# A change to a kernel

A Trainium2 kernel in Tile. Each change is traced through the code before it is run; then its result is given, and at the end why.

## The inputs

From the reference program:

~~~python
D_MODEL = 1024
BATCH = 1
SEQ = 1024
DEPTH = 2
DEC_BATCH = 8
DEC_SEQ = 16
PAST_LEN = 128
CHUNK = 64
N_MIXERS = 2
N_A_LAYERS = (DEPTH + 1) // 2
N_B_LAYERS = DEPTH // 2
CONV_WIDTH = 4
EPS = 1e-6
D_RNN = D_MODEL
LRU_BLOCKS = 4
LRU_BLOCK_W = D_RNN // LRU_BLOCKS
LRU_C = 8.0
SSD_EXPAND = 2
D_INNER = SSD_EXPAND * D_MODEL
SSD_HEAD_DIM = 64
SSD_HEADS = D_INNER // SSD_HEAD_DIM
SSD_GROUPS = 4
SSD_HPG = SSD_HEADS // SSD_GROUPS
SSD_STATE = 128
SSD_GN = SSD_GROUPS * SSD_STATE
SSD_CONV_DIM = D_INNER + 2 * SSD_GN
SSD_IN_DIM = D_INNER + SSD_CONV_DIM + SSD_HEADS
D_FF = -(-8 * D_MODEL // (3 * 256)) * 256
kernel_name = 'hybrid_rglru_ssd_stream_step'
~~~

The reference program's inputs, by name, type and shape:

~~~text
x_prompt: float32 [1, 1024, 1024]
x_sample: float32 [8, 16, 1024]
state_lru_conv: float32 [1, 8, 3, 1024]
state_lru_h: float32 [1, 8, 1024]
state_ssd_conv: float32 [1, 8, 3, 3072]
state_ssd: float32 [1, 8, 32, 64, 128]
norm_mix_pre: float32 [2, 1024]
norm_mix_post: float32 [2, 1024]
norm_ffn_pre: float32 [2, 1024]
norm_ffn_post: float32 [2, 1024]
lru_w_in: float32 [1, 1024, 2048]
lru_conv_w: float32 [1, 4, 1024]
lru_conv_b: float32 [1, 1024]
lru_w_r: float32 [1, 4, 256, 256]
lru_b_r: float32 [1, 4, 256]
lru_w_i: float32 [1, 4, 256, 256]
lru_b_i: float32 [1, 4, 256]
lru_lambda: float32 [1, 1024]
lru_w_out: float32 [1, 1024, 1024]
ssd_w_in: float32 [1, 1024, 5152]
ssd_conv_w: float32 [1, 4, 3072]
ssd_conv_b: float32 [1, 3072]
ssd_dt_bias: float32 [1, 32]
ssd_a_log: float32 [1, 32]
ssd_d: float32 [1, 32]
ssd_norm: float32 [1, 2048]
ssd_w_out: float32 [1, 2048, 1024]
ffn_w_gate: float32 [2, 1024, 2816]
ffn_w_up: float32 [2, 1024, 2816]
ffn_w_down: float32 [2, 2816, 1024]
~~~

## The kernel

This version passes the check below. Parts that the changes do not touch are left out, as marked.

~~~python
from contextlib import ExitStack
import numpy as np
import concourse.bass as bass
import concourse.tile as tile
from concourse import bass_utils, mybir
from concourse._compat import with_exitstack
F32 = mybir.dt.float32
F32R = mybir.dt.float32r
AF = mybir.ActivationFunctionType
ALU = mybir.AluOpType
P = 128
D = 1024
KD = 8
SEQ, NS, LS = 1024, 8, 16
T = SEQ + NS * LS
TB, NTB = 384, 3
NQ = SEQ + NS * (LS + 3)
NPAD = NQ + 3
QC = NQ // 3
SQ0 = SEQ + 3
RW = 1180
DFF = 2816
NFF = DFF // P
NGF = NFF // 2
DIN = 2048
NG, HPG, HD, NST = 4, 8, 64, 128
NH = NG * HPG
NT = T // P
NC = SEQ // P
EPS = 1e-6
MUL, ADD, SUB, MIN, MAX = ALU.mult, ALU.add, ALU.subtract, ALU.min, ALU.max
def plan():
    u = [("rec", 0), ("rec", 1), ("rec", 2), ("rec", 3), ("gate", 0), ("rec", 4), ("rec", 5), ("gate", 1),
         ("rec", 6), ("gate", 2), ("rec", 7), ("gbr", 0), ("gbr", 1), ("gate", 3)]
    u += [("gbr", m) for m in range(2, 8)]
    u += [("lout", m) for m in range(8)]
    def ffn(l):
        r = []
        for b in range(NGF):
            r += [("fg", l, 2 * b), ("fu", l, 2 * b)]
            if 1 <= b < NGF - 1:
                r += [("fd", l, b - 1, 0), ("fd", l, b - 1, 1)]
            r += [("fg", l, 2 * b + 1), ("fu", l, 2 * b + 1)]
        return r + [("fd", l, b, h) for b in (NGF - 2, NGF - 1) for h in range(2)]
    u += ffn(0)
    u += [("dt",)]
    for g in range(NG):
        u += [("B", g), ("C", g)] + [("x", g, t) for t in range(4)]
    u += [("z", g, t) for g in range(NG) for t in range(4)]
    u += [("sout", s, m) for s in range(2) for m in range(KD)]
    u += ffn(1)
    return u
def lay_unit(d, w):
    def mt(a, c0):
        return a[:, c0:c0 + P].reshape(KD, P, P).transpose(1, 0, 2).reshape(P, 1024)
    k = d[0]
    if k == "rec":
        return mt(w["lru_w_in"][0], D + d[1] * P)
    if k == "gbr":
        return mt(w["lru_w_in"][0], d[1] * P)
    if k == "gate":
        r = w["lru_w_r"][0, d[1]].reshape(2, P, 256).transpose(1, 0, 2)
        i = w["lru_w_i"][0, d[1]].reshape(2, P, 256).transpose(1, 0, 2)
# ... lines 64 to 89 left out
PV = {}
# ... lines 91 to 95 left out
NPV = _o
CS = {}
# ... lines 98 to 101 left out
NCS = _o
def fm(v):
    n = v.shape[0] // P
    return v.reshape(n, P, *v.shape[1:]).swapaxes(0, 1).reshape(P, -1)
# ... lines 106 to 108 left out
    xt = np.ascontiguousarray(x.T).reshape(KD, P, T)
    wu = np.stack([lay_unit(d, w) for d in plan()])
    pv = np.zeros((P, NPV), np.float32)
    def put(n, a):
        pv[:, PV[n][0]:PV[n][1]] = a
# ... lines 114 to 129 left out
    same = i[:, None] // LS == i[None, :] // LS
# ... lines 131 to 137 left out
IN_SHAPES = dict(xt=(KD, P, T), wu=(len(plan()), P, 1024), pv=(P, NPV), cs=(P, NCS), scs=(24, P, 24),
                 s0=(NG, NS, P, 512))
OUT_SHAPES = dict(yt=(KD, P, T), lco=(P, KD, 27), lho=(P, KD, 9), sco=(24, P, 27), sp=(NG, P, 512),
                  ss=(NG, NS, P, 512))
def lay_outputs(r):
    y = r["yt"].reshape(D, T).T
    lco = r["lco"].transpose(1, 0, 2).reshape(D, 9, 3).transpose(1, 2, 0)
    lho = r["lho"].transpose(1, 0, 2).reshape(D, 9).T
    sco = r["sco"].reshape(3072, 9, 3).transpose(1, 2, 0)
    sp = r["sp"].transpose(0, 2, 1).reshape(1, 1, NH, HD, NST)
    ss = r["ss"].transpose(1, 0, 3, 2).reshape(1, NS, NH, HD, NST)
    c = np.ascontiguousarray
    return (c(y[:SEQ].reshape(1, SEQ, D)), c(y[SEQ:].reshape(NS, LS, D)),
            c(lco[None, :1]), c(lho[None, :1]), c(sco[None, :1]), c(sp),
            c(lco[None, 1:]), c(lho[None, 1:]), c(sco[None, 1:]), c(ss))
def seg(tb):
    return tb * TB, TB if tb < 2 else SEQ - 2 * TB
class Trunk:
    def __init__(self, ctx, tc, i, o):
        self.tc, self.nc, self.i, self.o = tc, tc.nc, i, o
        self.cp = ctx.enter_context(tc.tile_pool(name="cp", bufs=1))
        self.wp = ctx.enter_context(tc.tile_pool(name="wp", bufs=4))
        self.ap = ctx.enter_context(tc.tile_pool(name="ap", bufs=3))
        self.rp = ctx.enter_context(tc.tile_pool(name="rp", bufs=17))
        self.tp = ctx.enter_context(tc.tile_pool(name="tp", bufs=4))
        self.sm = ctx.enter_context(tc.tile_pool(name="sm", bufs=2))
        self.pm = ctx.enter_context(tc.tile_pool(name="pm", bufs=4, space=bass.MemoryType.PSUM))
        self.px = ctx.enter_context(tc.tile_pool(name="px", bufs=4, space=bass.MemoryType.PSUM))
        self.dr = ctx.enter_context(tc.tile_pool(name="dr", bufs=1, space=bass.MemoryType.DRAM))
        self.units = plan()
        self.n_raw = self.n_prep = self.n_take = 0
# ... lines 169 to 172 left out
    def nm(self, s):
        self.uid += 1
        return f"{s}_{self.uid}"
    def get(self, pool, tag, n, dt, s, bufs=None):
        t = pool.tile([P, n], dt, tag=tag, name=self.nm(s), bufs=bufs)
        self.allocs.setdefault(tag, []).append(t.tensor.name)
        return t
    def fifo(self):
# ... lines 181 to 189 left out
        for names in self.allocs.values():
            names = sorted(names, key=first.get)
            for a, b in zip(names, names[1:]):
                for w in writers[b]:
                    self.tc.add_manual_dep(w, writers[a][0].name, info, reason="slot order")
    def row(self, dt=F32, s="row"):
        return self.get(self.rp, "row", RW, dt, s)
    def tmp(self, n=TB, dt=F32, s="tmp"):
        return self.get(self.tp, "tmp", n, dt, s)
    def psm(self):
        return self.get(self.pm, "mm", 512, F32, "mm")
    def psx(self):
        return self.get(self.px, "aux", 512, F32, "aux")
    def pair(self, s):
        t = self.get(self.ap, "big", 2 * KD * TB, F32R, s)
        return t[:, :KD * TB], t[:, KD * TB:]
    def ahead(self, raw=2, prep=2):
        nc = self.nc
        while self.n_raw < min(len(self.units), self.n_take + raw):
            t = self.get(self.wp, "wr", 1024, F32, "wr", 2)
            nc.sync.dma_start(t, self.i["wu"][self.n_raw])
            self.raws[self.n_raw] = t
            self.n_raw += 1
        while self.n_prep < min(len(self.units), self.n_take + prep):
            r = self.raws.pop(self.n_prep)
            h, l = self.get(self.wp, "wh", 1024, F32R, "wh"), self.get(self.wp, "wl", 1024, F32R, "wl")
            nc.scalar.copy(h, r)
            nc.vector.tensor_tensor(out=l, in0=r, in1=h.bitcast(F32), op=SUB)
            self.preps[self.n_prep] = (h, l)
            self.n_prep += 1
    def take(self, *want):
        assert self.units[self.n_take] == want, (self.units[self.n_take], want)
        self.n_take += 1
        self.ahead(raw=2, prep=1)
        return self.preps.pop(self.n_take - 1)
    def mm3(self, ps, wh, wl, rh, rl, first, last):
        mm = self.nc.tensor.matmul
        mm(ps, wh, rh, start=first, stop=False)
        mm(ps, wh, rl, start=False, stop=False)
        mm(ps, wl, rh, start=False, stop=last)
    def gemm(self, w, act, n=TB):
        ps = self.psm()
        (wh, wl), (rh, rl) = w, act
        for k in range(KD):
            self.mm3(ps[:, :n], wh[:, k * P:(k + 1) * P], wl[:, k * P:(k + 1) * P],
                     rh[:, k * TB:(k + 1) * TB], rl[:, k * TB:(k + 1) * TB], k == 0, k == KD - 1)
        return ps
    def sumsq(self, srcs):
        nc = self.nc
        s = self.tmp(s="ss")
        nc.scalar.activation(s, srcs[0], AF.Square)
        for a in srcs[1:]:
            q = self.tmp(s="sq")
            nc.scalar.activation(q, a, AF.Square)
            nc.vector.tensor_tensor(out=s, in0=s, in1=q, op=ADD)
        return s
    def rstd_bc(self, s, n):
        nc = self.nc
        ps = self.psx()
        for c in range(3):
            nc.tensor.matmul(ps[:, c:c + 1], s[:, c * P:(c + 1) * P], self.ones[:, 0:1], start=True, stop=True)
        r = self.get(self.sm, "rs", 8, F32, "rs", 4)
        nc.scalar.activation(r[:, 0:3], ps[:, 0:3], AF.Sqrt, bias=self.eps, scale=1.0 / n)
        nc.vector.reciprocal(r[:, 4:7], r[:, 0:3])
        dg = self.tmp(s="dg")
        for c in range(3):
            nc.vector.tensor_scalar(out=dg[:, c * P:(c + 1) * P], in0=self.ident, scalar1=r[:, 4 + c:5 + c],
                                    scalar2=None, op0=MUL)
        pb = self.psx()
        nc.tensor.matmul(pb[:, :TB], self.ones, dg, start=True, stop=True)
        return pb
    def split(self, tb, rows):
        nc = self.nc
        h, l = self.pair("yhl")
        for k in range(KD):
            d = slice(k * TB, (k + 1) * TB)
            src = rows[k][:, tb * TB:(tb + 1) * TB]
            nc.scalar.copy(h[:, d], src)
            nc.vector.tensor_tensor(out=l[:, d], in0=src, in1=h[:, d].bitcast(F32), op=SUB)
        return h, l
    def pre_norm(self, tb, rows, gi):
        nc = self.nc
        c = slice(tb * TB, (tb + 1) * TB)
        s = self.sumsq([r[:, c] for r in rows])
        pb = self.rstd_bc(s, D)
        h, l = self.pair("hn")
        for k in range(KD):
            d = slice(k * TB, (k + 1) * TB)
            t = self.tmp(s="hn")
            nc.vector.scalar_tensor_tensor(out=t, in0=rows[k][:, c], scalar=self.pv("g", gi * 8 + k), in1=pb[:, :TB],
                                           op0=MUL, op1=MUL)
            nc.scalar.copy(h[:, d], t)
            nc.vector.tensor_tensor(out=l[:, d], in0=t, in1=h[:, d].bitcast(F32), op=SUB)
        return h, l
    def boundary(self, tb, rows, xin, gpost, gpre, xout):
        nc = self.nc
        c = slice(tb * TB, (tb + 1) * TB)
        s = self.sumsq([r[:, c] for r in rows])
        pb = self.rstd_bc(s, D)
        for k in range(KD):
            xk = self.get(self.tp, "xk", TB, F32, "xk", 2)
            nc.sync.dma_start(xk, xin[k][:, c])
            r = rows[k][:, c]
            nc.vector.scalar_tensor_tensor(out=r, in0=r, scalar=self.pv("g", gpost * 8 + k), in1=pb[:, :TB],
                                           op0=MUL, op1=MUL)
            nc.gpsimd.tensor_tensor(out=r, in0=r, in1=xk, op=ADD)
            nc.sync.dma_start(xout[k][:, c], r)
        return self.pre_norm(tb, rows, gpre) if gpre is not None else None
    def pv(self, n, j, w=1):
        a = PV[n][0] + j
        return self.pvt[:, a:a + w]
    def cst(self, n):
        return self.cs[:, CS[n][0]:CS[n][1]]
    def evac_pad(self, ps, row, tb):
        nc = self.nc
        c0, n = seg(tb)
        nc.scalar.copy(row[:, 3 + c0:3 + c0 + n], ps[:, :n])
        if tb == 2:
            v = row[:, SQ0:SQ0 + 152].rearrange("p (b s) -> p b s", s=19)
            nc.scalar.copy(v[:, :, 3:19], ps[:, n:TB].rearrange("p (b s) -> p b s", s=LS))
    def pad_row(self, state):
        nc = self.nc
        row = self.row(s="pad")
        v = row[:, SQ0:SQ0 + 152].rearrange("p (b s) -> p b s", s=19)
        nc.gpsimd.memset(row[:, 0:3], 0.0)
        nc.gpsimd.tensor_copy(v[:, :, 0:3], state.rearrange("p (b s) -> p b s", s=3))
        return row
    def conv(self, row, out, cw, cb, cso):
        nc = self.nc
        v = row[:, SQ0:SQ0 + 152].rearrange("p (b s) -> p b s", s=19)
        nc.gpsimd.tensor_copy(cso[:, 0:3], row[:, SEQ:SEQ + 3])
        nc.gpsimd.tensor_copy(cso[:, 3:27].rearrange("p (b s) -> p b s", s=3), v[:, :, 16:19])
        nc.scalar.activation(out[:, :NQ], row[:, :NQ], AF.Identity, bias=cb, scale=cw[:, 0:1])
        for k in range(1, 4):
            nc.vector.scalar_tensor_tensor(out=out[:, :NQ], in0=row[:, k:k + NQ], scalar=cw[:, k:k + 1],
                                           in1=out[:, :NQ], op0=MUL, op1=ADD)
    def softplus(self, out, x, t1, t2, t3):
        nc = self.nc
        V = nc.vector
        nc.scalar.activation(t1, x, AF.Abs)
        nc.scalar.activation(t1, t1, AF.Exp, scale=-1.0)
        V.tensor_scalar(out=t2, in0=t1, scalar1=2.0, scalar2=None, op0=ADD)
        V.reciprocal(t2, t2)
        V.tensor_tensor(out=t1, in0=t1, in1=t2, op=MUL)
        V.tensor_tensor(out=t2, in0=t1, in1=t1, op=MUL)
        V.tensor_scalar(out=t3, in0=t2, scalar1=1.0 / 17, scalar2=None, op0=MUL)
        for n in (15, 13, 11, 9, 7, 5, 3):
            V.scalar_tensor_tensor(out=t3, in0=t3, scalar=1.0 / n, in1=t2, op0=ADD, op1=MUL)
        V.scalar_tensor_tensor(out=t3, in0=t3, scalar=1.0, in1=t1, op0=ADD, op1=MUL)
        V.tensor_scalar(out=t1, in0=x, scalar1=0.0, scalar2=None, op0=MAX)
        V.scalar_tensor_tensor(out=out, in0=t3, scalar=2.0, in1=t1, op0=MUL, op1=ADD)
    def lru(self, hn):
        nc = self.nc
        V, A, G = nc.vector, nc.scalar, nc.gpsimd
        lt = self.cp.tile([P, 48], F32, tag="lt", name="lt")
        nlam, spos, sneg = lt[:, 0:8], lt[:, 8:16], lt[:, 16:24]
        V.tensor_scalar(out=nlam, in0=self.pv("lam", 0, 8), scalar1=-1.0, scalar2=None, op0=MUL)
        self.softplus(spos, nlam, lt[:, 24:32], lt[:, 32:40], lt[:, 40:48])
        V.tensor_scalar(out=spos, in0=spos, scalar1=8.0, scalar2=None, op0=MUL)
        V.tensor_scalar(out=sneg, in0=spos, scalar1=-1.0, scalar2=None, op0=MUL)
        lco = self.cp.tile([P, KD * 27], F32, tag="lco", name="lco")
        lho = self.cp.tile([P, KD * 9], F32, tag="lho", name="lho")
        recs, xcs, xch, xcl = {}, {}, {}, {}
        def rec_tb(w, m, tb):
            if m not in recs:
                recs[m] = self.pad_row(self.pv("lcs", m * 24, 24))
            ps = self.gemm(w, hn[tb])
            self.evac_pad(ps, recs[m], tb)
            if tb == 2:
                xcs[m] = self.row(s="xc")
                self.conv(recs.pop(m), xcs[m], self.pv("lcw", m * 4, 4), self.pv("lcb", m), lco[:, m * 27:m * 27 + 27])
                xch[m], xcl[m] = self.row(F32R, "xch"), self.row(F32R, "xcl")
                A.copy(xch[m][:, :NQ], xcs[m][:, :NQ])
                V.tensor_tensor(out=xcl[m][:, :NQ], in0=xcs[m][:, :NQ], in1=xch[m][:, :NQ].bitcast(F32), op=SUB)
        def gate(w, k):
            wh, wl = w
            for j in range(2):
                m = 2 * k + j
                rt, it, at = self.row(s="r"), self.row(s="i"), self.row(s="a")
                for dst, o, b in ((rt, 0, "lbr"), (it, 256, "lbi")):
                    for c in range(3):
                        ps = self.psm()
                        cc = slice(c * QC, (c + 1) * QC)
                        for q in range(2):
                            ws = slice(q * 512 + o + j * P, q * 512 + o + (j + 1) * P)
                            self.mm3(ps[:, :QC], wh[:, ws], wl[:, ws], xch[2 * k + q][:, cc], xcl[2 * k + q][:, cc],
                                     q == 0, q == 1)
                        A.activation(dst[:, cc], ps[:, :QC], AF.Sigmoid, bias=self.pv(b, m))
                n = slice(0, NQ)
                A.activation(at[:, n], rt[:, n], AF.Exp, scale=sneg[:, m:m + 1])
                A.activation(rt[:, n], rt[:, n], AF.Tanh, scale=spos[:, m:m + 1])
                x = xcs[m]
                V.tensor_tensor(out=x[:, n], in0=x[:, n], in1=it[:, n], op=MUL)
                A.activation(it[:, n], at[:, n], AF.Square)
                V.scalar_tensor_tensor(out=rt[:, n], in0=it[:, n], scalar=1.0, in1=rt[:, n], op0=ADD, op1=MUL)
                A.activation(rt[:, n], rt[:, n], AF.Sqrt)
                V.tensor_tensor(out=x[:, n], in0=x[:, n], in1=rt[:, n], op=MUL)
                pa = at[:, SQ0 - 1:SQ0 + 151].rearrange("p (b s) -> p b s", s=19)[:, :, 0]
                px = x[:, SQ0 - 1:SQ0 + 151].rearrange("p (b s) -> p b s", s=19)[:, :, 0]
                G.memset(pa, 0.0)
                G.tensor_copy(px, self.pv("lh", m * 8, 8))
                V.tensor_tensor_scan(out=x[:, n], data0=at[:, n], data1=x[:, n], initial=0.0, op0=MUL, op1=ADD)
                vx = x[:, SQ0:SQ0 + 152].rearrange("p (b s) -> p b s", s=19)
                G.tensor_copy(lho[:, m * 9:m * 9 + 1], x[:, SEQ - 1:SEQ])
                G.tensor_copy(lho[:, m * 9 + 1:m * 9 + 9], vx[:, :, 15])
        def gbr_tb(w, m, tb):
            ps = self.gemm(w, hn[tb])
            t = self.tmp(s="gelu")
            A.activation(t, ps[:, :TB], AF.Gelu_apprx_tanh)
            c0, n = seg(tb)
            x = xcs[m]
            V.tensor_tensor(out=x[:, c0:c0 + n], in0=x[:, c0:c0 + n], in1=t[:, :n], op=MUL)
            if tb == 2:
                vx = x[:, SQ0:SQ0 + 152].rearrange("p (b s) -> p b s", s=19)[:, :, 0:LS]
                V.tensor_tensor(out=vx, in0=vx, in1=t[:, n:TB].rearrange("p (b s) -> p b s", s=LS), op=MUL)
        ws = [self.take("rec", m) for m in range(4)]
        for tb in range(NTB):
            for m in range(4):
                rec_tb(ws[m], m, tb)
        gate(self.take("gate", 0), 0)
        for ms, k in (((4, 5), 1), ((6,), 2), ((7,), None)):
            for m in ms:
                w = self.take("rec", m)
                for tb in range(NTB):
                    rec_tb(w, m, tb)
            if k is not None:
                gate(self.take("gate", k), k)
        nc.sync.dma_start(self.o["lco"].rearrange("p a b -> p (a b)"), lco)
        for m in (0, 1):
            w = self.take("gbr", m)
            for tb in range(NTB):
                gbr_tb(w, m, tb)
        gate(self.take("gate", 3), 3)
        nc.sync.dma_start(self.o["lho"].rearrange("p a b -> p (a b)"), lho)
        for m in (2, 3, 4, 5):
            w = self.take("gbr", m)
            for tb in range(NTB):
                gbr_tb(w, m, tb)
        ws = {m: self.take("gbr", m) for m in (6, 7)}
        gh = {}
        for tb in range(NTB):
# ... lines 431 to 446 left out
        mix = []
        res = []
        for half in range(2):
            ws = [self.take("lout", m) for m in range(4 * half, 4 * half + 4)]
            mix += [self.row(s="mix") for _ in range(4)]
            for tb in range(NTB):
                for j in range(4):
                    ps = self.gemm(ws[j], gh[tb])
                    A.copy(mix[4 * half + j][:, tb * TB:(tb + 1) * TB], ps[:, :TB])
                if half:
                    res.append(self.boundary(tb, mix, self.i["xt"], 1, 2, self.xs[0]))
        return res
    def ffn(self, l, hn, xin, xout, gpre):
        nc = self.nc
        V, A = nc.vector, nc.scalar
        acc = [None] * KD
        act = {}
        def up_tb(wg, wu, f, tb):
            if f not in act:
                act[f] = (self.row(F32R, "ah"), self.row(F32R, "al"))
            pg, pu = self.gemm(wg, hn[tb]), self.gemm(wu, hn[tb])
            t = self.tmp(s="silu")
            A.activation(t, pg[:, :TB], AF.Silu)
            V.tensor_tensor(out=t, in0=t, in1=pu[:, :TB], op=MUL)
            c = slice(tb * TB, (tb + 1) * TB)
            ah, al = act[f]
            A.copy(ah[:, c], t)
            V.tensor_tensor(out=al[:, c], in0=t, in1=ah[:, c].bitcast(F32), op=SUB)
        def down_tb(w, b, h, tb):
            wh, wl = w
            c = slice(tb * TB, (tb + 1) * TB)
            for m in range(4):
                ps = self.psm()
                for q in range(2):
                    ws = slice(q * 512 + m * P, q * 512 + (m + 1) * P)
                    ah, al = act[2 * b + q]
                    self.mm3(ps[:, :TB], wh[:, ws], wl[:, ws], ah[:, c], al[:, c], q == 0, q == 1)
                d = 4 * h + m
                if b == 0:
                    if tb == 0:
                        acc[d] = self.row(s="acc")
                    A.copy(acc[d][:, c], ps[:, :TB])
                else:
                    V.tensor_tensor(out=acc[d][:, c], in0=acc[d][:, c], in1=ps[:, :TB], op=ADD)
        for b in range(NGF):
            if b == 0:
                ws = [(self.take("fg", l, f), self.take("fu", l, f)) for f in range(2)]
                for tb in range(NTB):
                    for f in range(2):
                        up_tb(*ws[f], f, tb)
                continue
            w = self.take("fg", l, 2 * b), self.take("fu", l, 2 * b)
            for tb in range(NTB):
                up_tb(*w, 2 * b, tb)
            if b < NGF - 1:
                for h in range(2):
                    w = self.take("fd", l, b - 1, h)
                    for tb in range(NTB):
                        down_tb(w, b - 1, h, tb)
            w = self.take("fg", l, 2 * b + 1), self.take("fu", l, 2 * b + 1)
            for tb in range(NTB):
                up_tb(*w, 2 * b + 1, tb)
        last = [(b, h) for b in (NGF - 2, NGF - 1) for h in range(2)]
        ws = [self.take("fd", l, b, h) for b, h in last]
        res = []
        for tb in range(NTB):
            for w, (b, h) in zip(ws, last):
                down_tb(w, b, h, tb)
            res.append(self.boundary(tb, acc, xin, l * 4 + 3, gpre, xout))
        return res
    def dt_prep(self, w, hn):
        nc = self.nc
        V, A, G = nc.vector, nc.scalar, nc.gpsimd
        raw = self.row(s="dtr")
        for tb in range(NTB):
            ps = self.gemm(w, hn[tb])
            A.copy(raw[:NH, tb * TB:(tb + 1) * TB], ps[:NH, :TB])
        pt = self.psx()
        for c in range(NT):
            nc.tensor.transpose(pt[:, c * NH:(c + 1) * NH], raw[:NH, c * P:(c + 1) * P], self.ident[:NH, :NH])
        n = NT * NH
        q = self.row(s="dtq")
        dt, acs, dec, bd = (q[:, j * n:(j + 1) * n] for j in range(4))
        bds = self.cp.tile([P, NS * NH], F32, tag="bds", name="bds")
        r1 = self.row(s="dt1")
        t1, t2, t3, xr = (r1[:, j * n:(j + 1) * n] for j in range(4))
        V.tensor_tensor(out=xr.rearrange("p (c h) -> p c h", h=NH), in0=pt[:, :n].rearrange("p (c h) -> p c h", h=NH),
                        in1=self.pv("dtb", 0, NH).unsqueeze(1).to_broadcast([P, NT, NH]), op=ADD)
        self.softplus(dt, xr, t1, t2, t3)
        a = t2[:, :NH]
        A.activation(a, self.pv("alog", 0, NH), AF.Exp)
        dA = xr
        V.scalar_tensor_tensor(out=dA.rearrange("p (c h) -> p c h", h=NH), in0=dt.rearrange("p (c h) -> p c h", h=NH),
                               scalar=-1.0, in1=a.unsqueeze(1).to_broadcast([P, NT, NH]), op0=MUL, op1=MUL)
        k = NC * NH
        pa = self.psx()
        nc.tensor.matmul(pa[:, :k], self.cst("U"), dA[:, :k], start=True, stop=True)
        nc.tensor.matmul(pa[:, k:n], self.cst("Ub"), dA[:, k:n], start=True, stop=True)
        A.copy(acs, pa[:, :n])
        pb = self.psx()
        nc.tensor.matmul(pb[:, :k], self.ones, dA[:, :k], start=True, stop=True)
        nc.tensor.matmul(pb[:, k:n], self.cst("bones"), dA[:, k:n], start=True, stop=True)
        V.tensor_tensor(out=dec, in0=pb[:, :n], in1=acs, op=SUB)
        A.activation(dec, dec, AF.Exp)
        A.activation(bd[:, :k], pb[:, :k], AF.Exp)
        dm = t3[:, :NS * NH]
        for b in range(NS):
            V.tensor_scalar(out=dm[:, b * NH:(b + 1) * NH], in0=dA[:, k:n], scalar1=self.cst("sm")[:, b:b + 1],
                            scalar2=None, op0=MUL)
        pc = self.psx()
        nc.tensor.matmul(pc[:, :NS * NH], self.ones, dm, start=True, stop=True)
        A.activation(bds[:, :NS * NH], pc[:, :NS * NH], AF.Exp)
        aT = self.row(s="aT")
        for c in range(NT):
            if c % 4 == 0:
                pd = self.psx()
            nc.tensor.matmul(pd[:NH, (c % 4) * P:(c % 4 + 1) * P], dA[:, c * NH:(c + 1) * NH],
                             self.cst("U" if c < NC else "Ub"), start=True, stop=True)
            if c % 4 == 3 or c == NT - 1:
                c0 = c // 4 * 4
                A.copy(aT[:NH, c0 * P:(c + 1) * P], pd[:NH, :(c + 1 - c0) * P])
        nc.sync.dma_start(self.acd, aT[:NH, :T])
        return dt, acs, dec, bd, bds
    def core(self, g, q5):
        nc = self.nc
        V, A, G, M = nc.vector, nc.scalar, nc.gpsimd, nc.tensor
        dt, acs, dec, bd, bds = q5
        srow = self.row(s="S")
        for c in range(NT):
# ... lines 576 to 638 left out
            if not smp:
                pst = self.psx()
                M.matmul(pst, btok, xw, start=True, stop=True)
                if c == 0:
                    S = srow[:, 0:512]
                    A.copy(S, pst)
                else:
# ... lines 646 to 649 left out
                    S = S2
# ... lines 651 to 655 left out
                    V.tensor_scalar(out=bm, in0=btok, scalar1=self.cst("sm")[:, b:b + 1], scalar2=None, op0=MUL)
# ... lines 657 to 664 left out
    def ssd(self, hn, xin, xout):
        nc = self.nc
        V, A, G = nc.vector, nc.scalar, nc.gpsimd
        recs = {}
        def conv_tb(w, g, a, tb):
            mt = a * 4 + g if a == 4 else (20 + g if a == 5 else g * 4 + a)
            if (g, a) not in recs:
                st = self.get(self.sm, "cst", 24, F32, "cst", 4)
                nc.sync.dma_start(st, self.i["scs"][mt])
                recs[g, a] = self.pad_row(st)
            ps = self.gemm(w, hn[tb])
            r = recs[g, a]
            self.evac_pad(ps, r, tb)
            if tb == 2:
                xc = self.row(s="xc")
                co = self.get(self.sm, "cso", 27, F32, "cso", 4)
                self.conv(r, xc, self.pv("scw", mt * 4, 4), self.pv("scb", mt), co)
                nc.sync.dma_start(self.o["sco"][mt], co)
                A.activation(r[:, :SEQ], xc[:, :SEQ], AF.Silu)
                vx = xc[:, SQ0:SQ0 + 152].rearrange("p (b s) -> p b s", s=19)[:, :, 0:LS]
                A.activation(r[:, SEQ:T].rearrange("p (b s) -> p b s", s=LS), vx, AF.Silu)
                slot = {4: 0, 5: 1}.get(a, a + 2)
                nc.sync.dma_start(self.xbc[g][:, slot, :], r[:, :T])
                recs.pop((g, a))
        names = lambda g: [(("B", g), 4), (("C", g), 5)] + [(("x", g, t), t) for t in range(4)]
        q5 = self.dt_prep(self.take("dt"), hn)
        todo = [chunk for g in range(NG) for chunk in [self.core(g, q5)] * NT]
        credit = 0
        def advance(n, g_ready):
            nonlocal credit
            credit = min(credit + n, 3)
            while credit >= 1 and self.core_done < g_ready * NT:
                next(todo[self.core_done], None)
                self.core_done += 1
                credit -= 1
        for g in range(NG):
            us = names(g)
            if g == 0:
                ws = [(self.take(*n), a) for n, a in us[:3]]
                for tb in range(NTB):
                    for w, a in ws:
                        conv_tb(w, g, a, tb)
                us = us[3:]
            for n, a in us:
                w = self.take(*n)
                for tb in range(NTB):
                    conv_tb(w, g, a, tb)
                advance(1.5, g)
        for g in range(NG):
            ss = self.row(s="ssq")
            ys = []
            for t in range(4):
                advance(1.5, NG)
                w = self.take("z", g, t)
                y = self.row(s="y")
                ys.append(y)
                nc.sync.dma_start(y[:, :T], self.ysc[g][:, t, :])
                for tb in range(NTB):
                    c = slice(tb * TB, (tb + 1) * TB)
                    ps = self.gemm(w, hn[tb])
                    z = self.tmp(s="z")
                    A.activation(z, ps[:, :TB], AF.Silu)
                    V.tensor_tensor(out=y[:, c], in0=y[:, c], in1=z, op=MUL)
                    if t == 0:
                        A.activation(ss[:, c], y[:, c], AF.Square)
                    else:
                        q = self.tmp(s="ysq")
                        A.activation(q, y[:, c], AF.Square)
                        V.tensor_tensor(out=ss[:, c], in0=ss[:, c], in1=q, op=ADD)
            for tb in range(NTB):
                c = slice(tb * TB, (tb + 1) * TB)
                pb = self.rstd_bc(ss[:, c], 512)
                for t in range(4):
                    V.scalar_tensor_tensor(out=ys[t][:, c], in0=ys[t][:, c], scalar=self.pv("sng", g * 4 + t),
                                           in1=pb[:, :TB], op0=MUL, op1=MUL)
            for t in range(4):
                nc.sync.dma_start(self.ysc2[g][:, t, :], ys[t][:, :T])
        acc, res = [], []
        for s in range(2):
            yr = []
            for t in range(KD):
                r = self.row(s="yr")
                nc.sync.dma_start(r[:, :T], self.ysc2[2 * s + t // 4][:, t % 4, :])
                yr.append(r)
            yh = [self.split(tb, yr) for tb in range(NTB)]
            for half in range(2):
                ms = range(4 * half, 4 * half + 4)
                ws = [self.take("sout", s, m) for m in ms]
                for tb in range(NTB):
                    c = slice(tb * TB, (tb + 1) * TB)
                    for w, m in zip(ws, ms):
                        ps = self.gemm(w, yh[tb])
                        if s == 0:
                            if tb == 0:
                                acc.append(self.row(s="acc"))
                            A.copy(acc[m][:, c], ps[:, :TB])
                        else:
                            V.tensor_tensor(out=acc[m][:, c], in0=acc[m][:, c], in1=ps[:, :TB], op=ADD)
                    if s and half:
                        res.append(self.boundary(tb, acc, xin, 5, 6, xout))
        return res
    def run(self):
        nc = self.nc
        self.pvt = self.cp.tile([P, NPV], F32, tag="pv", name="pvt")
        self.cs = self.cp.tile([P, NCS], F32, tag="cs", name="cs")
        self.eps = self.cp.tile([P, 1], F32, tag="eps", name="eps")
        self.ident, self.ones = self.cst("ident"), self.cst("ones")
        nc.gpsimd.memset(self.eps, EPS)
        self.xs = [[self.dr.tile([P, T], F32, tag=f"xs{j}{k}", name=f"xs{j}{k}") for k in range(KD)]
                   for j in range(3)]
        self.xbc = [self.dr.tile([P, 6, T], F32, tag=f"xbc{g}", name=f"xbc{g}") for g in range(NG)]
        self.ysc = [self.dr.tile([P, 4, T], F32, tag=f"ysc{g}", name=f"ysc{g}") for g in range(NG)]
        self.ysc2 = [self.dr.tile([P, 4, T], F32, tag=f"ysd{g}", name=f"ysd{g}") for g in range(NG)]
        self.acd = self.dr.tile([NH, T], F32, tag="acd", name="acd")
        nc.sync.dma_start(self.cs, self.i["cs"])
        nc.sync.dma_start(self.pvt, self.i["pv"])
        xr = [self.row(s="x") for _ in range(KD)]
        for tb in range(NTB):
            c = slice(tb * TB, (tb + 1) * TB)
            for k in range(KD):
                nc.sync.dma_start(xr[k][:, c], self.i["xt"][k][:, c])
            if tb == 0:
                self.ahead()
        hn = [self.pre_norm(tb, xr, 0) for tb in range(NTB)]
        hn = self.lru(hn)
        hn = self.ffn(0, hn, self.xs[0], self.xs[1], 4)
        hn = self.ssd(hn, self.xs[1], self.xs[2])
        self.ffn(1, hn, self.xs[2], self.o["yt"], None)
        assert self.n_take == len(self.units)
        self.fifo()
@with_exitstack
def trunk_kernel(ctx: ExitStack, tc: tile.TileContext, ins: dict, outs: dict):
    Trunk(ctx, tc, ins, outs).run()
def kernel(**inputs):
    import concourse.bacc as bacc
    nc = bacc.Bacc("TRN2", target_bir_lowering=False, num_devices=1)
    arrays = lay_inputs(inputs)
    ins = {n: nc.dram_tensor(f"in_{n}", a.shape, F32, kind="ExternalInput").ap() for n, a in arrays.items()}
    outs = {n: nc.dram_tensor(f"out_{n}", s, F32, kind="ExternalOutput").ap() for n, s in OUT_SHAPES.items()}
    with tile.TileContext(nc) as tc:
        trunk_kernel(tc, ins, outs)
    r = bass_utils.run_bass_kernel_spmd(nc, [{f"in_{n}": a for n, a in arrays.items()}], core_ids=[0])
    return lay_outputs({n: np.asarray(r.results[0][f"out_{n}"]) for n in OUT_SHAPES})
~~~

## The check

Each version is built for the chip and then run in the instruction-level simulator with its race detector on. The run must end, and the outputs must be finite and agree with the reference within bounds. A version can fail by a data race, a semaphore race, a deadlock, NaN or inf, wrong values, a read of memory that it has not written, or a refusal by the build. The simulator fills memory that was never written with NaN and refuses most reads of bytes that still belong to an earlier tile. Tile gives a tile its slot at its first write; tiles of one tag take their slots in the order in which the code first writes them, while other ready work may be reordered; a deadlock over slots is found when the kernel is built.

## Change 1, to the kernel above

~~~diff
--- before.py
+++ after.py
@@ -38,10 +38,10 @@
         r = []
         for b in range(NGF):
             r += [("fg", l, 2 * b), ("fu", l, 2 * b)]
-            if 1 <= b < NGF - 1:
+            if b:
                 r += [("fd", l, b - 1, 0), ("fd", l, b - 1, 1)]
             r += [("fg", l, 2 * b + 1), ("fu", l, 2 * b + 1)]
-        return r + [("fd", l, b, h) for b in (NGF - 2, NGF - 1) for h in range(2)]
+        return r + [("fd", l, NGF - 1, h) for h in range(2)]
     u += ffn(0)
     u += [("dt",)]
     for g in range(NG):
@@ -159,7 +159,7 @@
         self.wp = ctx.enter_context(tc.tile_pool(name="wp", bufs=4))
         self.ap = ctx.enter_context(tc.tile_pool(name="ap", bufs=3))
         self.rp = ctx.enter_context(tc.tile_pool(name="rp", bufs=17))
-        self.tp = ctx.enter_context(tc.tile_pool(name="tp", bufs=4))
+        self.tp = ctx.enter_context(tc.tile_pool(name="tp", bufs=6))
         self.sm = ctx.enter_context(tc.tile_pool(name="sm", bufs=2))
         self.pm = ctx.enter_context(tc.tile_pool(name="pm", bufs=4, space=bass.MemoryType.PSUM))
         self.px = ctx.enter_context(tc.tile_pool(name="px", bufs=4, space=bass.MemoryType.PSUM))
@@ -234,6 +234,20 @@
             self.mm3(ps[:, :n], wh[:, k * P:(k + 1) * P], wl[:, k * P:(k + 1) * P],
                      rh[:, k * TB:(k + 1) * TB], rl[:, k * TB:(k + 1) * TB], k == 0, k == KD - 1)
         return ps
+    def split(self, tb, srcs, scale=None):
+        nc = self.nc
+        h, l = self.pair("hl")
+        for k in range(KD):
+            d = slice(k * TB, (k + 1) * TB)
+            if scale is None:
+                nc.scalar.copy(h[:, d], srcs[k])
+                nc.vector.tensor_tensor(out=l[:, d], in0=srcs[k], in1=h[:, d].bitcast(F32), op=SUB)
+            else:
+                g = self.pv("g", scale * 8 + k)
+                nc.scalar.activation(h[:, d], srcs[k], AF.Copy, scale=g)
+                nc.vector.scalar_tensor_tensor(out=l[:, d], in0=srcs[k], scalar=g, in1=h[:, d].bitcast(F32),
+                                               op0=MUL, op1=SUB)
+        return h, l
     def sumsq(self, srcs):
         nc = self.nc
         s = self.tmp(s="ss")
@@ -241,60 +255,63 @@
         for a in srcs[1:]:
             q = self.tmp(s="sq")
             nc.scalar.activation(q, a, AF.Square)
-            nc.vector.tensor_tensor(out=s, in0=s, in1=q, op=ADD)
+            nc.gpsimd.tensor_tensor(out=s, in0=s, in1=q, op=ADD)
         return s
     def rstd_bc(self, s, n):
         nc = self.nc
+        V = nc.vector
         ps = self.psx()
         for c in range(3):
             nc.tensor.matmul(ps[:, c:c + 1], s[:, c * P:(c + 1) * P], self.ones[:, 0:1], start=True, stop=True)
-        r = self.get(self.sm, "rs", 8, F32, "rs", 4)
-        nc.scalar.activation(r[:, 0:3], ps[:, 0:3], AF.Sqrt, bias=self.eps, scale=1.0 / n)
-        nc.vector.reciprocal(r[:, 4:7], r[:, 0:3])
+        r = self.get(self.sm, "rs", 16, F32, "rs", 2)
+        v, q, y, t = (r[:, 4 * j:4 * j + 3] for j in range(4))
+        V.tensor_scalar(out=v, in0=ps[:, 0:3], scalar1=1.0 / n, scalar2=EPS, op0=MUL, op1=ADD)
+        nc.scalar.activation(q, v, AF.Sqrt)
+        V.reciprocal(y, q)
+        V.tensor_tensor(out=t, in0=y, in1=y, op=MUL)
+        V.tensor_tensor(out=t, in0=t, in1=v, op=MUL)
+        V.tensor_scalar(out=t, in0=t, scalar1=-0.5, scalar2=1.5, op0=MUL, op1=ADD)
+        V.tensor_tensor(out=y, in0=y, in1=t, op=MUL)
         dg = self.tmp(s="dg")
         for c in range(3):
-            nc.vector.tensor_scalar(out=dg[:, c * P:(c + 1) * P], in0=self.ident, scalar1=r[:, 4 + c:5 + c],
-                                    scalar2=None, op0=MUL)
+            V.tensor_scalar(out=dg[:, c * P:(c + 1) * P], in0=self.ident, scalar1=y[:, c:c + 1],
+                            scalar2=None, op0=MUL)
         pb = self.psx()
         nc.tensor.matmul(pb[:, :TB], self.ones, dg, start=True, stop=True)
         return pb
-    def split(self, tb, rows):
-        nc = self.nc
-        h, l = self.pair("yhl")
+    def load_x(self, tb, src):
+        ts = []
+        for k0 in range(0, KD, 3):
+            r = self.row(s="x")
+            for k in range(k0, min(k0 + 3, KD)):
+                t = r[:, (k - k0) * TB:(k - k0 + 1) * TB]
+                self.nc.sync.dma_start(t, src[k][:, tb * TB:(tb + 1) * TB])
+                ts.append(t)
+        return ts
+    def pre(self, tb, srcs, gi):
+        if tb == 0:
+            self.rs = self.row(s="rstd")
+        hl = self.split(tb, srcs, gi)
+        pb = self.rstd_bc(self.sumsq(srcs), D)
+        self.nc.scalar.copy(self.rs[:, tb * TB:(tb + 1) * TB], pb[:, :TB])
+        return hl
+    def boundary(self, tb, rows, xin, gpost, gpre, xout):
+        nc = self.nc
+        c = slice(tb * TB, (tb + 1) * TB)
+        xt = self.load_x(tb, xin)
+        pb = self.rstd_bc(self.sumsq([r[:, c] for r in rows]), D)
         for k in range(KD):
-            d = slice(k * TB, (k + 1) * TB)
-            src = rows[k][:, tb * TB:(tb + 1) * TB]
-            nc.scalar.copy(h[:, d], src)
-            nc.vector.tensor_tensor(out=l[:, d], in0=src, in1=h[:, d].bitcast(F32), op=SUB)
-        return h, l
-    def pre_norm(self, tb, rows, gi):
-        nc = self.nc
-        c = slice(tb * TB, (tb + 1) * TB)
-        s = self.sumsq([r[:, c] for r in rows])
-        pb = self.rstd_bc(s, D)
-        h, l = self.pair("hn")
-        for k in range(KD):
-            d = slice(k * TB, (k + 1) * TB)
-            t = self.tmp(s="hn")
-            nc.vector.scalar_tensor_tensor(out=t, in0=rows[k][:, c], scalar=self.pv("g", gi * 8 + k), in1=pb[:, :TB],
-                                           op0=MUL, op1=MUL)
-            nc.scalar.copy(h[:, d], t)
-            nc.vector.tensor_tensor(out=l[:, d], in0=t, in1=h[:, d].bitcast(F32), op=SUB)
-        return h, l
-    def boundary(self, tb, rows, xin, gpost, gpre, xout):
-        nc = self.nc
-        c = slice(tb * TB, (tb + 1) * TB)
-        s = self.sumsq([r[:, c] for r in rows])
-        pb = self.rstd_bc(s, D)
-        for k in range(KD):
-            xk = self.get(self.tp, "xk", TB, F32, "xk", 2)
-            nc.sync.dma_start(xk, xin[k][:, c])
             r = rows[k][:, c]
             nc.vector.scalar_tensor_tensor(out=r, in0=r, scalar=self.pv("g", gpost * 8 + k), in1=pb[:, :TB],
                                            op0=MUL, op1=MUL)
-            nc.gpsimd.tensor_tensor(out=r, in0=r, in1=xk, op=ADD)
-            nc.sync.dma_start(xout[k][:, c], r)
-        return self.pre_norm(tb, rows, gpre) if gpre is not None else None
+            nc.vector.tensor_tensor(out=xt[k], in0=xt[k], in1=r, op=ADD)
+            nc.sync.dma_start(xout[k][:, c], xt[k])
+        return self.pre(tb, xt, gpre) if gpre is not None else None
+    def scaled(self, out, ps, tb, lo=0, hi=TB):
+        i, r = ps[:, lo:hi], self.rs[:ps.shape[0], tb * TB + lo:tb * TB + hi]
+        if len(out.shape) == 3:
+            i, r = (a.rearrange("p (b s) -> p b s", s=LS) for a in (i, r))
+        self.nc.vector.tensor_tensor(out=out, in0=i, in1=r, op=MUL)
     def pv(self, n, j, w=1):
         a = PV[n][0] + j
         return self.pvt[:, a:a + w]
@@ -303,10 +320,10 @@
     def evac_pad(self, ps, row, tb):
         nc = self.nc
         c0, n = seg(tb)
-        nc.scalar.copy(row[:, 3 + c0:3 + c0 + n], ps[:, :n])
+        self.scaled(row[:, 3 + c0:3 + c0 + n], ps, tb, 0, n)
         if tb == 2:
             v = row[:, SQ0:SQ0 + 152].rearrange("p (b s) -> p b s", s=19)
-            nc.scalar.copy(v[:, :, 3:19], ps[:, n:TB].rearrange("p (b s) -> p b s", s=LS))
+            self.scaled(v[:, :, 3:19], ps, tb, n, TB)
     def pad_row(self, state):
         nc = self.nc
         row = self.row(s="pad")
@@ -395,7 +412,8 @@
         def gbr_tb(w, m, tb):
             ps = self.gemm(w, hn[tb])
             t = self.tmp(s="gelu")
-            A.activation(t, ps[:, :TB], AF.Gelu_apprx_tanh)
+            self.scaled(t, ps, tb)
+            A.activation(t, t, AF.Gelu_apprx_tanh)
             c0, n = seg(tb)
             x = xcs[m]
             V.tensor_tensor(out=x[:, c0:c0 + n], in0=x[:, c0:c0 + n], in1=t[:, :n], op=MUL)
@@ -466,9 +484,11 @@
                 act[f] = (self.row(F32R, "ah"), self.row(F32R, "al"))
             pg, pu = self.gemm(wg, hn[tb]), self.gemm(wu, hn[tb])
             t = self.tmp(s="silu")
-            A.activation(t, pg[:, :TB], AF.Silu)
+            self.scaled(t, pg, tb)
+            A.activation(t, t, AF.Silu)
             V.tensor_tensor(out=t, in0=t, in1=pu[:, :TB], op=MUL)
             c = slice(tb * TB, (tb + 1) * TB)
+            V.tensor_tensor(out=t, in0=t, in1=self.rs[:, c], op=MUL)
             ah, al = act[f]
             A.copy(ah[:, c], t)
             V.tensor_tensor(out=al[:, c], in0=t, in1=ah[:, c].bitcast(F32), op=SUB)
@@ -498,21 +518,23 @@
             w = self.take("fg", l, 2 * b), self.take("fu", l, 2 * b)
             for tb in range(NTB):
                 up_tb(*w, 2 * b, tb)
+            for h in range(2):
+                wd = self.take("fd", l, b - 1, h)
+                for tb in range(NTB):
+                    down_tb(wd, b - 1, h, tb)
+            w = self.take("fg", l, 2 * b + 1), self.take("fu", l, 2 * b + 1)
             if b < NGF - 1:
+                for tb in range(NTB):
+                    up_tb(*w, 2 * b + 1, tb)
+        wd = [self.take("fd", l, NGF - 1, h) for h in range(2)]
+        res = []
+        for j in range(NTB + 1):
+            if j < NTB:
+                up_tb(*w, NFF - 1, j)
+            if j:
                 for h in range(2):
-                    w = self.take("fd", l, b - 1, h)
-                    for tb in range(NTB):
-                        down_tb(w, b - 1, h, tb)
-            w = self.take("fg", l, 2 * b + 1), self.take("fu", l, 2 * b + 1)
-            for tb in range(NTB):
-                up_tb(*w, 2 * b + 1, tb)
-        last = [(b, h) for b in (NGF - 2, NGF - 1) for h in range(2)]
-        ws = [self.take("fd", l, b, h) for b, h in last]
-        res = []
-        for tb in range(NTB):
-            for w, (b, h) in zip(ws, last):
-                down_tb(w, b, h, tb)
-            res.append(self.boundary(tb, acc, xin, l * 4 + 3, gpre, xout))
+                    down_tb(wd[h], NGF - 1, h, j - 1)
+                res.append(self.boundary(j - 1, acc, xin, l * 4 + 3, gpre, xout))
         return res
     def dt_prep(self, w, hn):
         nc = self.nc
@@ -520,7 +542,7 @@
         raw = self.row(s="dtr")
         for tb in range(NTB):
             ps = self.gemm(w, hn[tb])
-            A.copy(raw[:NH, tb * TB:(tb + 1) * TB], ps[:NH, :TB])
+            self.scaled(raw[:NH, tb * TB:(tb + 1) * TB], ps[:NH], tb)
         pt = self.psx()
         for c in range(NT):
             nc.tensor.transpose(pt[:, c * NH:(c + 1) * NH], raw[:NH, c * P:(c + 1) * P], self.ident[:NH, :NH])
@@ -723,7 +745,8 @@
                     c = slice(tb * TB, (tb + 1) * TB)
                     ps = self.gemm(w, hn[tb])
                     z = self.tmp(s="z")
-                    A.activation(z, ps[:, :TB], AF.Silu)
+                    self.scaled(z, ps, tb)
+                    A.activation(z, z, AF.Silu)
                     V.tensor_tensor(out=y[:, c], in0=y[:, c], in1=z, op=MUL)
                     if t == 0:
                         A.activation(ss[:, c], y[:, c], AF.Square)
@@ -746,7 +769,7 @@
                 r = self.row(s="yr")
                 nc.sync.dma_start(r[:, :T], self.ysc2[2 * s + t // 4][:, t % 4, :])
                 yr.append(r)
-            yh = [self.split(tb, yr) for tb in range(NTB)]
+            yh = [self.split(tb, [r[:, tb * TB:(tb + 1) * TB] for r in yr]) for tb in range(NTB)]
             for half in range(2):
                 ms = range(4 * half, 4 * half + 4)
                 ws = [self.take("sout", s, m) for m in ms]
@@ -767,9 +790,7 @@
         nc = self.nc
         self.pvt = self.cp.tile([P, NPV], F32, tag="pv", name="pvt")
         self.cs = self.cp.tile([P, NCS], F32, tag="cs", name="cs")
-        self.eps = self.cp.tile([P, 1], F32, tag="eps", name="eps")
         self.ident, self.ones = self.cst("ident"), self.cst("ones")
-        nc.gpsimd.memset(self.eps, EPS)
         self.xs = [[self.dr.tile([P, T], F32, tag=f"xs{j}{k}", name=f"xs{j}{k}") for k in range(KD)]
                    for j in range(3)]
         self.xbc = [self.dr.tile([P, 6, T], F32, tag=f"xbc{g}", name=f"xbc{g}") for g in range(NG)]
@@ -778,14 +799,12 @@
         self.acd = self.dr.tile([NH, T], F32, tag="acd", name="acd")
         nc.sync.dma_start(self.cs, self.i["cs"])
         nc.sync.dma_start(self.pvt, self.i["pv"])
-        xr = [self.row(s="x") for _ in range(KD)]
+        xt = []
         for tb in range(NTB):
-            c = slice(tb * TB, (tb + 1) * TB)
-            for k in range(KD):
-                nc.sync.dma_start(xr[k][:, c], self.i["xt"][k][:, c])
+            xt.append(self.load_x(tb, self.i["xt"]))
             if tb == 0:
                 self.ahead()
-        hn = [self.pre_norm(tb, xr, 0) for tb in range(NTB)]
+        hn = [self.pre(tb, xt[tb], 0) for tb in range(NTB)]
         hn = self.lru(hn)
         hn = self.ffn(0, hn, self.xs[0], self.xs[1], 4)
         hn = self.ssd(hn, self.xs[1], self.xs[2])
~~~

### Trace

1. The diff, its main hunks:
   - `plan().ffn`: the `fd` units of block NGF-2 move into the loop, leaving two at the end.
   - `tp` goes from 4 to 6 buffers, and tag `xk` disappears.
   - A new `split(tb, srcs, scale)` makes a pair of tag `big` from the unnormalised input times g.
   - `sumsq` adds on gpsimd. `rstd_bc` uses `rs` of 16 columns with 2 buffers and a Newton step.
   - `load_x` packs three 384-column blocks into one `row` tile.
   - `pre` writes a new `row` tile, `self.rs`. `boundary` adds into the x tiles and calls `pre`.
   - `scaled` multiplies PSUM by `self.rs`. It is used in `evac_pad`, `gbr_tb`, `up_tb`, `dt_prep` and the z loop.
   - The end of `ffn` interleaves `up_tb(j)` with `down_tb(j-1)` and `boundary(j-1)`.
   - In `run`, `eps` is removed and the x loads go through `load_x`.

2. Unit order. For b=0 the code takes fg0, fu0, fg1, fu1, and the plan lists the same. For b=1 it takes fg2, fu2, fd(0,0), fd(0,1), fg3, fu3. For b=10 it takes fg20, fu20, fd(9,0), fd(9,1), fg21, fu21. Then come fd(10,0) and fd(10,1), which matches the plan. The assertion in `take` holds.

3. Space. Before, `tmp` had 4 and `xk` 2 slots of 1536 bytes; now `tmp` has 6 slots, the same bytes. `rs` was 8×4 bytes×4 slots = 128, and is now 16×4×2 = 128. `eps` goes away. There is no growth.

4. New operands.
   - The gpsimd ADD in `sumsq` works on SBUF tiles `s` and `q`, which come from `tmp`, so it touches no PSUM.
   - `scaled` runs on vector with one PSUM input `ps` and one SBUF input `self.rs`, so the limit of one PSUM tensor input (the Trainium skill, PSUM — Partial Sum Buffer) is kept.
   - In `rstd_bc`, v, q, y and t are columns 0:3, 4:7, 8:11 and 12:15. Each is written before it is read.
   - `load_x` uses 3×384 = 1152 columns of RW = 1180, in 3 rows per tb.

5. Arithmetic. The rstd factor depends only on the token, which is a column of the gemm output, so it commutes with the matmul. In `up_tb`, silu(pg·rs)·pu·rs is right. In `dt_prep`, `ps[:NH]` gives `self.rs[:32, ...]`, and the shapes agree. The algebra closes.

6. Row slots, since `rp` has `bufs=17` and `self.rs` is a new long-lived tenant. How long does it live in `lru`? `pre(0)` first writes it, and the last reader there is `self.scaled(t, ps, tb)` in `gbr_tb`, for m up to 7, after every gate. It therefore holds one slot through all rec and gate work.

7. Start of `lru`. The x rows are 9 and rs is the tenth. The four pad rows make 14, which fits. The x rows are freed by `pre`, which needs none of the later rows. The convolutions of m=0..3 each add xc, xch and xcl and free a pad. After them the live rows are rs 1 + xc 4 + xch/xcl 8 = 13.

8. Gate 0 adds rt, it and at, making 16. They are freed after the scan, so j=1 can follow. After gate 0, xch/xcl of 0 and 1 are released. The live rows are rs 1 + xc0..3 (4) + xch/xcl of 2, 3 (4) = 9.

9. rec 4: pad makes 10, and xc, xch, xcl make 13. The pad is released, leaving 12. rec 5: pad makes 13, the three others 16, and the release leaves 15. Listed: rs; xc0..xc5 (6); xch and xcl of 2, 3, 4, 5 (8). The sum is 15.

10. Gate 1 (m=2, j=0) asks for rt, it and at, which needs 18 rows against 17. rt takes slot 16 and it takes slot 17. at is first written by `A.activation(at[:, n], rt[:, n], AF.Exp, ...)` and needs a free slot. Can any of the 17 be released without at?
    - rt is read by that very activation and again by Tanh, Sqrt and the product.
    - it is rewritten from `at` by `A.activation(it[:, n], at[:, n], AF.Square)`.
    - xch/xcl of 2 and 3 are read again for j=1. Those sums are drained into the rt and it rows of j=1, which come after at in the order of first writes. There are 12 groups against 4 `mm` slots, so the matmuls cannot all finish ahead.
    - xch/xcl of 4 and 5 are read by gate 2, whose own output rows are later still.
    - xc0 and xc1 are read by `gbr_tb` of units taken after gate 1. xc2 and xc3 wait for gate 1 itself, and xc4 and xc5 for gate 2.
    - rs is read by `evac_pad` for rec 6 and rec 7, and then by `gbr_tb`.

11. Could the gbr work for m=0 and 1 run early and free rows? Its weights come from the `wh` tag with 4 buffers, in order after gate 1, rec 6, gate 2 and rec 7. rec 6 evacuates into a pad row that follows at in the `row` order. Even with the gbr sums done, rs is still wanted by rec 6 and by later gbr units. xc0 and xc1 are also still wanted as gated values; the later lines that consume them are left out. Weights for gbr 0 need slots passed on through rec 6 and gate 2, which are stuck. This route is closed.

12. Could xc4, xch4 and the like take their slots later than at? Tiles of one tag are first written in the code's order, and rec 4 and rec 5 are coded before `gate(self.take("gate", 1), 1)`. They come first. For comparison, the earlier version had no rs, so the count here was 14 + 3 = 17, exactly `bufs`. The added resident row is the one too many. The deadlock is independent of schedule.

13. Remaining: the end of `ffn(0)`. At j=1, `boundary(0, ...)` with gpre=4 calls `pre(0)`, which sets `self.rs = self.row(s="rstd")` and writes columns 0:384 only. At j=2, `up_tb(*w, 21, 2)` reads `self.rs[:, 768:1152]` of that new tile. Those columns are written only in `boundary(2)`, at j=3. This reads another tile's leftover bytes and would be refused in simulation.

14. Rows at that point: acc 8, act 4, old rs 1, x 3 and new rs 1 make 17, which fits. In the ffn body at b=1, rs 1, act 4 + 2, acc 8 and act 2 make 17, which fits.

15. Other left-out parts (fifo, part of lru after the gates, core) are not needed. Two faults stand. The read of unwritten rs columns in `ffn(0)` would show only when the program runs. The row slots at gate 1 run out while the kernel is being scheduled, on every order, and that comes first. The forecast is a slot deadlock found at build.

Verdict before the run: it deadlocks (chance of passing: 2 in 100).

### Result

The version deadlocked.

~~~text
DeadlockException: Deadlock detected!
Tile cst_1291_10889 (needed by I-10890, InstDMACopy from kernel.py::695) is waiting for a slot of tag 'cst' of pool 'sm' (bufs=4); all of that tag's slots are held by cst_1257_10493, cst_1260_10524, cst_1263_10555, cst_1281_10787.
Tile wh_188_1455 (needed by I-1457, InstTensorCopy from kernel.py::216) is waiting for a slot of tag 'wh' of pool 'wp' (bufs=4); all of that tag's slots are held by wh_126_993, wh_136_1092, wh_157_1224, wh_167_1323.
Tile wr_197_1553 (needed by I-1554, InstDMACopy from kernel.py::210) is waiting for a slot of tag 'wr' of pool 'wp' (bufs=2); all of that tag's slots are held by wr_166_1321, wr_187_1453.
Tile a_140_1098 (needed by I-1147, InstActivation from kernel.py::396) is waiting for a slot of tag 'row' of pool 'rp' (bufs=17); all of that tag's slots are held by i_139_1097, r_138_1096, rstd_16_167, xc_122_980, xc_132_1079, xc_79_635, xc_83_673, xc_87_711, xc_91_749, xch_123_987, xch_133_1086, xch_88_718, xch_92_756, xcl_124_988, xcl_134_1087, xcl_89_719, xcl_93_757.
Tile mm_154_1194 (needed by I-1195, InstMatmult from kernel.py::227) is waiting for a slot of tag 'mm' of pool 'pm' (bufs=4); all of that tag's slots are held by mm_150_1162, mm_151_1170, mm_152_1178, mm_153_1186.
If the tiles on a line above must be live at the same time, raise bufs= for their tag or give some of them another tag.
  line 823, in kernel: with tile.TileContext(nc) as tc:
~~~

## Trying a fix

Steps 10 and 13 found both faults. The line for a_140_1098 lists 17 holders of `row`: rstd_16_167, six xc, eight xch/xcl, r_138_1096 and i_139_1097. A repair must do without the `a` row at gate 1 and keep old rs columns readable until `up_tb` has used them.

~~~diff
--- before.py
+++ after.py
@@ -290,6 +290,4 @@
         return ts
     def pre(self, tb, srcs, gi):
-        if tb == 0:
-            self.rs = self.row(s="rstd")
         hl = self.split(tb, srcs, gi)
         pb = self.rstd_bc(self.sumsq(srcs), D)
@@ -383,5 +381,5 @@
             for j in range(2):
                 m = 2 * k + j
-                rt, it, at = self.row(s="r"), self.row(s="i"), self.row(s="a")
+                rt, it = self.row(s="r"), self.row(s="i")
                 for dst, o, b in ((rt, 0, "lbr"), (it, 256, "lbi")):
                     for c in range(3):
@@ -394,10 +392,15 @@
                         A.activation(dst[:, cc], ps[:, :QC], AF.Sigmoid, bias=self.pv(b, m))
                 n = slice(0, NQ)
+                x = xcs[m]
+                V.tensor_tensor(out=x[:, n], in0=x[:, n], in1=it[:, n], op=MUL)
+                at = it
                 A.activation(at[:, n], rt[:, n], AF.Exp, scale=sneg[:, m:m + 1])
                 A.activation(rt[:, n], rt[:, n], AF.Tanh, scale=spos[:, m:m + 1])
-                x = xcs[m]
-                V.tensor_tensor(out=x[:, n], in0=x[:, n], in1=it[:, n], op=MUL)
-                A.activation(it[:, n], at[:, n], AF.Square)
-                V.scalar_tensor_tensor(out=rt[:, n], in0=it[:, n], scalar=1.0, in1=rt[:, n], op0=ADD, op1=MUL)
+                for c in range(3):
+                    cc = slice(c * QC, (c + 1) * QC)
+                    sq = self.psx()
+                    A.activation(sq[:, :QC], at[:, cc], AF.Square)
+                    V.scalar_tensor_tensor(out=rt[:, cc], in0=sq[:, :QC], scalar=1.0, in1=rt[:, cc],
+                                           op0=ADD, op1=MUL)
                 A.activation(rt[:, n], rt[:, n], AF.Sqrt)
                 V.tensor_tensor(out=x[:, n], in0=x[:, n], in1=rt[:, n], op=MUL)
@@ -805,4 +808,5 @@
             if tb == 0:
                 self.ahead()
+        self.rs = self.row(s="rstd")
         hn = [self.pre(tb, xt[tb], 0) for tb in range(NTB)]
         hn = self.lru(hn)
~~~

Gate 1 now needs 15 + 2 = 17 rows. The square passes through `aux` in three pieces of 392 columns, so SBUF does not grow. One `rs` tile, rewritten block by block after its readers, removes the unwritten read. It stays live through `sout`, where 8 `yr`, 8 `acc` and `rs` also make 17. The main risk is the row demand of the left-out part of `core`, which the first deadlock may have hidden; a pass is more likely than not. Chance of passing: 72 in 100.

The patched version passed the check.

The run confirms a build without deadlock and outputs within bounds, on the simulator and not on a chip. No run tested the two repairs, in the gate and of `self.rs`, apart. "A repair must do without the `a` row" is too strong: fewer live `xc` and `xch`/`xcl` rows would also do. The patch cures both faults. It gives up overlap: `AF.Exp` now waits for the product that reads `it`, and one `row` slot stays with `rs`.

## Why change 1 failed

The deciding rule is from the check's text: a tile takes a slot of its tag at its first write, in the code's order, and waits if all are held. Before the change, the absence of an rstd row kept the peak at exactly 17.

The second fault has its own rule: a new tile carries none of the old tile's values. Rebinding `self.rs` at block 0 sends later readers of other blocks to columns not yet written. Before the change nothing read a stored rstd, since `pre_norm` put the factor into `h` and `l`.

On a chip. The build stops while the instructions are being ordered, so no program exists and nothing reaches a chip.

The trace in hindsight. The forecast was right, by the real cause. Step 10 decided it, on the count of 15 from step 9.

Step 10 is off in one number: "There are 12 groups against 4 `mm` slots". The sums at issue are those of j = 1, two destinations times three column blocks, so 6. The message shows four of them held, `mm_150` to `mm_153`, with `mm_154` waiting. The conclusion stands.

The result agrees with step 11: `wh_188` waits with all four `wh` slots held.

Step 13's second fault, `up_tb` at j = 2 reading unwritten columns 768:1152 of the new rs, was never reached by a run, since the build stopped first. The patched version does not have it: its single `rs` tile keeps the old columns until `boundary(2)` rewrites them.

To carry over. When a change adds a long-lived tile to a tag, recount the live tiles at every peak of that tag, including tiles still needed by later units, before trusting `bufs`.
